# A change to a kernel

A Trainium2 kernel in Tile for eight cores. Each change is traced through the code before it is run; then its result is given, and at the end why.

## The inputs

From the reference program:

~~~python
D_MODEL = 1024
BATCH = 1
SEQ = 256
DEPTH = 2
GRID_W = 64
CTX_LEN = 256
NA_HEADS = 8
NA_HEAD_DIM = 64
NA_KH = 8
NA_KW = 16
NA_W = NA_HEADS * NA_HEAD_DIM
MLA_HEADS = 8
MLA_NOPE = 64
MLA_ROPE = 32
MLA_V = 64
MLA_Q_LORA = 256
MLA_KV_LORA = 128
MLA_OUT_W = MLA_HEADS * MLA_V
ROPE_THETA = 10000.0
Q_BLOCK = 128
MIX_W = NA_W + MLA_OUT_W
IN_COLS = 3 * NA_W + MLA_Q_LORA + MLA_KV_LORA + MLA_ROPE
SPLITS = [NA_W, 2 * NA_W, 3 * NA_W, 3 * NA_W + MLA_Q_LORA, 3 * NA_W + MLA_Q_LORA + MLA_KV_LORA]
POOL_WINDOWS = (2, 4, 8, 16)
POOL_GROUPS = len(POOL_WINDOWS)
POOL_GROUP = D_MODEL // POOL_GROUPS
FFN_DIM = 2816
N_EXPERTS = 8
TOP_K = 2
EXPERT_DIM = 3584
N_ATTN_LAYERS = (DEPTH + 1) // 2
N_POOL_LAYERS = DEPTH // 2
DEEPNORM_ALPHA = (2 * DEPTH) ** 0.25
DEEPNORM_BETA = (8 * DEPTH) ** -0.25
LN_EPS = 1e-5
RMS_EPS = 1e-6
kernel_name = 'hybrid_na_mla_pool_moe_trunk'
~~~

## The kernel

This version passes the check below. Parts that the changes do not touch are left out, as marked.

~~~python
import numpy as np
import ml_dtypes
import concourse.bass as bass
from concourse import mybir
F32 = mybir.dt.float32
BF = mybir.dt.bfloat16
I32 = mybir.dt.int32
U32 = mybir.dt.uint32
ACT = mybir.ActivationFunctionType
ALU = mybir.AluOpType
AX = mybir.AxisListType
ALL = ("core_a", "core_b", "hbm")
GROUPS = [list(range(8))]
ALPHA = 4 ** 0.25
BIG = -1.0e30
def input_shard_spec():
    return {
        "c": (None, ALL),
        "c_ctx": (ALL,),
        "mod_w": (None, ALL, None),
        "na_rel_bias": (None, ALL, None, None),
        "mla_w_q_up": (None, None, ALL),
# ... lines 23 to 29 left out
    }
def _tables():
    t = np.arange(256)
    inv = 1.0 / (10000.0 ** (np.arange(8, dtype=np.float32) / np.float32(8)))
# ... lines 34 to 70 left out
    return tq, tk, fold, mask, cnt
def _norm_t(nc, i, ptiles, sums, pst, sb, ident, pT):
    p = ptiles[i]
    ri = sb([128, 1])
    nc.vector.reciprocal(ri[:], sums[i][:])
    nc.vector.tensor_scalar(out=p[:], in0=p[:], scalar1=ri[:], scalar2=None, op0=ALU.mult)
    ptp = pst([128, 4, 128], BF)
    for kt in range(4):
        nc.tensor.transpose(ptp[:, kt, :], p[:, 128 * kt:128 * kt + 128], ident[:])
    dst = pT[:, i // 2, :, 128 * (i % 2):128 * (i % 2) + 128]
    if i % 2:
        nc.scalar.copy(dst, ptp[:])
    else:
        nc.vector.tensor_copy(dst, ptp[:])
def kernel(tc, ins, outs):
# ... lines 86 to 89 left out
    ident_d = nc.inline_tensor(np.eye(128).astype(bf), name="ident")
    flip_d = nc.inline_tensor(np.ascontiguousarray(np.eye(128)[::-1]).astype(bf), name="flip")
# ... lines 92 to 94 left out
    mask_d = nc.inline_tensor(np.ascontiguousarray(mask_np).astype(bf), name="namask")
# ... lines 96 to 98 left out
    io8_d = nc.inline_tensor(np.tile(np.arange(8, dtype=np.float32), (16, 1)), name="io8")
    io256_d = nc.inline_tensor(np.arange(1, 257).astype(bf).reshape(1, 256), name="io256")
    io512_d = nc.inline_tensor(np.arange(1, 513, dtype=np.float32).reshape(1, 512), name="io512")
    with (
        tc.sbuf_pool(name="const", bufs=1) as cp,
        tc.sbuf_pool(name="bw", bufs=1) as bp,
        tc.sbuf_pool(name="work", bufs=1) as kp,
        tc.sbuf_pool(name="moe", bufs=3) as ep,
        tc.tile_pool(name="psb", bufs=1, space=bass.MemoryType.PSUM) as psb,
        tc.tile_pool(name="ps", bufs=4, space=bass.MemoryType.PSUM) as ps,
    ):
        pid = nc.partition_id()
        uid = [0]
        early = tc.sbuf_pool(name="early", bufs=1)
        wp = early.__enter__()
        cur = [wp]
        def sb(shape, dt=F32, pool=None, name=None):
            uid[0] += 1
            return (pool or cur[0]).tile(shape, dt, name=name or f"t{uid[0]}")
        def pst(shape, dt=F32):
            return ps.tile(shape, dt, name="g")
        mm = nc.tensor.matmul
        def gather(send, pat, recv, alltoall=False):
            with tc.collective(replica_groups=GROUPS, shared_outs=[recv], sems=1) as cc:
                (r,) = cc.sems
                kw = {"rearrange": pat} if alltoall else {"repeat": pat}
                inc = cc.remote_dma_broadcast_einops(recv, send, remote_sem=r, **kw)
                cc.wait_inc(r, inc, acquire=[recv])
# ... lines 127 to 131 left out
        m0 = wp.tile([128, 2048], BF, name="m0")
        ld(out=m0[:, 0:1024], in_=ins["mod_w"][0, :, 0:1024])
        ld(out=m0[:, 1024:2048], in_=ins["mod_w"][0, :, 1024:2048])
        xown = wp.tile([64, 1024], BF, name="xown")
        ld(out=xown[0:32, :], in_=ins["x"][0, bass.ds(pid * 32, 32), :])
        ld(out=xown[32:64, :], in_=ins["ctx"][0, bass.ds(pid * 32, 32), :])
        ident = cp.tile([128, 128], BF, name="ident_s")
# ... lines 139 to 142 left out
        wlat = wp.tile([128, 8, 416], BF, name="wlat")
        for h in range(2):
            ld(out=wlat[:, 4 * h:4 * h + 4, :], in_=w_in[:, 4 * h:4 * h + 4, 1536:1952])
        tkt = cp.tile([64, 64], F32, name="tkt")
        ld(out=tkt[:], in_=tk_d[bass.ds(pid, 1), :, :].rearrange("a p f -> p (a f)"))
        fold = cp.tile([64, 128], F32, name="fold_s")
        ld(out=fold[:], in_=fold_d[:])
        prow2 = sb([75, 128], BF)
        ld(out=prow2[72:74, :], in_=ins["mla_q_norm"].rearrange("l (k p) -> (l k) p", p=128))
        ld(out=prow2[74:75, :], in_=ins["mla_kv_norm"][:, :])
        for i, nm in enumerate(("ln1_g", "ln1_b", "ln2_g", "ln2_b")):
# ... lines 154 to 156 left out
        wts = {}
        def then(out_, in_):
            steps.append((ld, out_, in_))
        def release(n, after=None):
            if after is not None:
                jk = sb([1, 1], after.dtype, pool=kp)
                ld(out=jk[:], in_=after)
            for _ in range(n):
                if steps:
                    f, o_, i_ = steps.pop(0)
                    f(out=o_, in_=i_)
        xtok = wp.tile([128, 4, 1024], BF, name="xtok")
# ... lines 169 to 172 left out
        wna = wp.tile([128, 8, 3, 64], BF, name="wna")
        for j in range(3):
            then(wna[:, :, j, :], w_in[:, :, bass.ds(pid * 64 + 512 * j, 64)])
        wq = wp.tile([128, 2, 128], BF, name="wq")
        then(wq[:, :, 0:96], ins["mla_w_q_up"][0].rearrange("(k p) c -> p k c", p=128))
        wkv = wp.tile([128, 128], BF, name="wkv")
        then(wkv[:], ins["mla_w_kv_up"][0])
        tq = cp.tile([128, 256], F32, name="tq_s")
        then(tq[:], tq_d[:])
        namask = cp.tile([128, 2, 256], BF, name="namask_s")
        then(namask[:], mask_d[:])
        nab = wp.tile([128, 2, 256], BF, name="nab")
# ... lines 185 to 189 left out
        flip = cp.tile([128, 128], BF, name="flip_s")
        then(flip[:], flip_d[:])
        N_E1 = len(steps)
        m1 = wp.tile([128, 4096], BF, name="m1")
        m2 = wp.tile([128, 6144], BF, name="m2")
# ... lines 195 to 198 left out
        wo = bp.tile([128, 1024], BF, name="wo")
        for j in range(2):
            then(wo[64 * j:64 * j + 64, :], ins["attn_w_out"][0, bass.ds(pid * 64 + 512 * j, 64), :])
        fg = bp.tile([128, 8, 352], BF, name="fg")
        fu = bp.tile([128, 8, 352], BF, name="fu")
# ... lines 204 to 207 left out
        cnt = cp.tile([128, 128], F32, name="cnt_s")
        then(cnt[:], cnt_d[bass.ds(pid, 1), :, :].rearrange("a p f -> p (a f)"))
        fd = bp.tile([128, 3, 1024], BF, name="fd")
# ... lines 211 to 213 left out
        pw = bp.tile([128, 4, 2, 256], BF, name="pw")
        then(pw[:], ins["pool_w"][0].rearrange("g (k p) c -> p g k c", p=128))
        rw = bp.tile([128, 8, 8], BF, name="rw")
        then(rw[:], ins["moe_router"][0].rearrange("(k p) e -> p k e", p=128))
        tri = cp.tile([128, 128], BF, name="tri_s")
        then(tri[:], tri_d[:])
        id8 = cp.tile([8, 8], F32, name="id8_s")
        then(id8[:], id8_d[:])
        io8 = cp.tile([16, 8], F32, name="io8_s")
        then(io8[:], io8_d[:])
        io256 = cp.tile([128, 256], BF, name="io256_s")
        then(io256[:], io256_d[:].to_broadcast([128, 256]))
        io512 = cp.tile([128, 512], F32, name="io512_s")
        then(io512[:], io512_d[:].to_broadcast([128, 512]))
        lnr = cp.tile([128, 2, 128], BF, name="lnr")
        for i, nm in enumerate(("ln2_g", "ln2_b")):
            then(lnr[:, i, :], ins[nm][1:2, bass.ds(pid * 128, 128)].to_broadcast([128, 128]))
        grow, brow = lnr[:, 0, :], lnr[:, 1, :]
        N_Y = len(steps) - N_E1 - N_E2
        def load_expert(e):
            pool_e = lp if e in (3, 4) else ep
            wgu = pool_e.tile([128, 2, 8, 448], BF, name="wgu")
            wd = pool_e.tile([128, 4, 1024], BF, name="wd")
            wts[e] = (wgu, wd)
            nc.gpsimd.memset(wd[0:64, 3, :], 0.0)
            for i, nm in enumerate(("moe_w_gate", "moe_w_up")):
                src = ins[nm][0, e].rearrange("(k p) c -> p k c", p=128)
                for hf in range(2):
                    then(wgu[:, i, 4 * hf:4 * hf + 4, :], src[:, 4 * hf:4 * hf + 4, :])
            dsrc = ins["moe_w_down"][0, e]
            for t in range(3):
                then(wd[:, t, :], dsrc[128 * t:128 * t + 128, :])
            then(wd[64:128, 3, :], dsrc[384:448, :])
        ones = cp.tile([128, 128], BF, name="ones")
        nc.vector.memset(ones[:], 1.0)
        onesm = cp.tile([128, 3, 128], BF, name="onesm")
        for i, n in enumerate((1024, 256, 128)):
            nc.vector.memset(onesm[:, i, :], 1.0 / n)
        onesf = cp.tile([128, 8], F32, name="onesf")
        nc.vector.memset(onesf[:], 1.0)
        eps6 = cp.tile([128, 1], F32, name="eps6")
# ... lines 255 to 261 left out
        s4 = sb([128, 4], BF)
# ... lines 263 to 273 left out
        release(N_E1, after=e1r[0:1, 0, 0:1])
# ... lines 275 to 277 left out
        xo = kp.tile([128, 8, 64], BF, name="xo")
        nc.vector.tensor_copy(xo[:], pxo[:])
        pt1 = pst([128, 96], BF)
        nc.tensor.transpose(pt1[:], prow1[:], ident[0:96, 0:96])
        mb = sb([128, 96], pool=kp)
        nc.vector.tensor_copy(mb[:], pt1[:])
        for o in (8, 32, 56, 80):
            nc.vector.tensor_scalar(out=mb[:, o:o + 8], in0=mb[:, o:o + 8], scalar1=1.0, scalar2=None, op0=ALU.add)
        pt2 = pst([128, 76], BF)
        nc.tensor.transpose(pt2[:, 0:75], prow2[:], ident[0:75, 0:75])
        par = sb([128, 75], pool=kp)
        nc.vector.tensor_copy(par[:], pt2[:, 0:75])
        def lnp(i, l):
            return par[:, 16 * i + 8 * l:16 * i + 8 * l + 8]
        gqk = par[:, 72:75]
        wkr = wp.tile([128, 8, 64], BF, name="wkr")
        nc.gpsimd.tensor_copy(wkr[:, :, 0:32], wlat[:, :, 384:416])
        for g in range(2):
            for h in range(2):
# ... lines 297 to 300 left out
        nc.vector.tensor_tensor(md[:], md[:], mb[:, 0:16].unsqueeze(1).to_broadcast([128, 2, 16]), ALU.add)
        def bc(v, n=32):
            return v.unsqueeze(2).to_broadcast([128, 8, n])
        ho = sb([128, 8, 64])
        hhi = sb([128, 8, 64], BF)
        hlo = sb([128, 8, 64], BF)
        for s in range(2):
            sl = slice(32 * s, 32 * s + 32)
            nc.vector.tensor_tensor(ho[:, :, sl], xo[:, :, sl], bc(md[:, s, 8:16]), ALU.mult)
            nc.vector.tensor_tensor(ho[:, :, sl], ho[:, :, sl], bc(md[:, s, 0:8]), ALU.add)
            nc.scalar.copy(hhi[:, :, sl], ho[:, :, sl])
        for s in range(2):
            sl = slice(32 * s, 32 * s + 32)
            nc.vector.tensor_tensor(hlo[:, :, sl], ho[:, :, sl], hhi[:, :, sl], ALU.subtract)
        pq = pst([128, 2, 32])
        for m in range(2):
            for i, hh in enumerate((hhi, hlo)):
                for k in range(8):
                    mm(pq[:, m, :], lhsT=wlat[:, k, 128 * m:128 * m + 128], rhs=hh[:, k, 0:32],
                       start=(k == 0 and i == 0), stop=(k == 7 and i == 1))
        pkv = pst([128, 64])
        pkr = pst([64, 64])
        for i, hh in enumerate((hhi, hlo)):
            for k in range(8):
                mm(pkv[:], lhsT=wlat[:, k, 256:384], rhs=hh[:, k, :], start=(k == 0 and i == 0), stop=(k == 7 and i == 1))
        sq = sb([128, 128], BF)
        nc.scalar.activation(sq[:, 0:64], pq[:].rearrange("p a b -> p (a b)"), ACT.Square)
        nc.scalar.activation(sq[:, 64:128], pkv[:], ACT.Square)
        for i, hh in enumerate((hhi, hlo)):
            for k in range(8):
                mm(pkr[:], lhsT=wkr[:, k, :], rhs=hh[:, k, :], start=(k == 0 and i == 0), stop=(k == 7 and i == 1))
        pss = pst([128, 96])
        for m in range(2):
            mm(pss[:, 0:32], lhsT=onesm[:, 1, :], rhs=sq[:, 32 * m:32 * m + 32], start=(m == 0), stop=(m == 1))
        mm(pss[:, 32:96], lhsT=onesm[:, 2, :], rhs=sq[:, 64:128], start=True, stop=True)
        rs = sb([128, 96])
        nc.scalar.activation(rs[:], pss[:], ACT.Ln, bias=eps6[:])
        nc.scalar.activation(rs[:], rs[:], ACT.Exp, scale=-0.5)
        trk = sb([64, 64])
        nc.vector.tensor_tensor(trk[:], pkr[:], tkt[:], ALU.mult)
        lat = sb([128, 192])
        for m in range(2):
            nc.vector.scalar_tensor_tensor(lat[:, 32 * m:32 * m + 32], pq[:, m, :], gqk[:, m:m + 1], rs[:, 0:32], ALU.mult, ALU.mult)
        nc.vector.scalar_tensor_tensor(lat[:, 64:128], pkv[:], gqk[:, 2:3], rs[:, 32:96], ALU.mult, ALU.mult)
        pfold = pst([128, 64])
        mm(pfold[:], lhsT=fold[:], rhs=trk[:], start=True, stop=True)
        nc.scalar.copy(lat[:, 128:192], pfold[:])
        e2 = sb([128, 384], BF)
        nc.vector.tensor_copy(e2[:, 0:192], lat[:])
        nc.vector.tensor_tensor(e2[:, 192:384], lat[:], e2[:, 0:192], ALU.subtract)
        xT = wp.tile([128, 8, 512], BF, name="xT")
        for t in range(4):
# ... lines 353 to 359 left out
        hT = wp.tile([128, 8, 512], BF, name="hT")
        lg = sb([128, 8, 384], BF)
        gather(e2[:], "R p f -> S p R f", lg[:])
        release(N_E2, after=lg[0:1, 0, 0:1])
        for s in range(2):
            for k in range(8):
                sl = slice(256 * (1 - s), 256 * (1 - s) + 256)
                if k % 4 == 3:
                    nc.scalar.activation(hT[:, k, sl], xT[:, k, sl], ACT.Identity,
                                         scale=md[:, s, 8 + k:9 + k], bias=md[:, s, k:k + 1])
                else:
                    nc.vector.tensor_scalar(out=hT[:, k, sl], in0=xT[:, k, sl], scalar1=md[:, s, 8 + k:9 + k],
                                            scalar2=md[:, s, k:k + 1], op0=ALU.mult, op1=ALU.add)
        for g in range(2):
            for h in range(2):
                nc.vector.tensor_copy(wq[:, :, 96 + 16 * g + 8 * h:104 + 16 * g + 8 * h],
                                      wq[:, :, 64 + 16 * g + 8 * (1 - h):72 + 16 * g + 8 * (1 - h)])
        pqa = pst([64, 256])
        for k in range(8):
            mm(pqa[:], lhsT=wna[:, k, 0, :], rhs=hT[:, k, 256:512], start=(k == 0), stop=(k == 7))
        qa = sb([64, 256], BF)
        nc.scalar.mul(qa[:], pqa[:], 0.125)
        pka = pst([64, 512])
        for k in range(8):
            mm(pka[:], lhsT=wna[:, k, 1, :], rhs=hT[:, k, :], start=(k == 0), stop=(k == 7))
        ka = sb([64, 512], BF)
        nc.vector.tensor_copy(ka[:], pka[:])
        scs = psb.tile([128, 4, 512], F32, name="yps")
        for t in range(2):
            mm(scs[:, t, :], lhsT=qa[:, 128 * t:128 * t + 128], rhs=ka[:], start=True, stop=False)
            mm(scs[:, t, 256:512], lhsT=flip[:], rhs=nab[:, t, :], start=False, stop=False)
            mm(scs[:, t, 256:512], lhsT=ident[:], rhs=namask[:, t, :], start=False, stop=True)
        pqm = pst([128, 256])
        n = 0
        for k in range(2):
            for o in (0, 192):
                mm(pqm[:].rearrange("p (r t) -> p r t", r=8), lhsT=wq[:, k, :], rhs=lg[:, :, o + 32 * k:o + 32 * k + 32],
                   start=(n == 0), stop=(n == 3))
                n += 1
        pkn = pst([64, 512])
        for i, o in enumerate((64, 256)):
            mm(pkn[:].rearrange("p (r t) -> p r t", r=8), lhsT=wkv[:, 0:64], rhs=lg[:, :, o:o + 64], start=(i == 0), stop=(i == 1))
        qf = sb([128, 256])
        nc.vector.tensor_tensor(qf[:], pqm[:], tq[:], ALU.mult)
        qhi = sb([128, 256], BF)
        nc.vector.tensor_copy(qhi[:], qf[:])
        qlo = sb([128, 256], BF)
        nc.vector.tensor_tensor(qlo[:], qf[:], qhi[:], ALU.subtract)
        khi = sb([128, 512], BF)
        klo = sb([128, 512], BF)
        nc.gpsimd.tensor_copy(khi[64:128, :].rearrange("p (r t) -> p r t", r=8), lg[64:128, :, 128:192])
        nc.gpsimd.tensor_copy(klo[64:128, :].rearrange("p (r t) -> p r t", r=8), lg[64:128, :, 320:384])
        nc.scalar.copy(khi[0:64, :], pkn[:])
        nc.vector.tensor_tensor(klo[0:64, :], pkn[:], khi[0:64, :], ALU.subtract)
        pva = pst([128, 4, 64])
        for t in range(4):
            for k in range(8):
                mm(pva[:, t, :], lhsT=hT[:, k, 128 * t:128 * t + 128], rhs=wna[:, k, 2, :], start=(k == 0), stop=(k == 7))
        for t in range(2):
            sl = slice(128 * t, 128 * t + 128)
            mm(scs[:, 2 + t, :], lhsT=qhi[:, sl], rhs=khi[:], start=True, stop=False)
            mm(scs[:, 2 + t, :], lhsT=qlo[:, sl], rhs=khi[:], start=False, stop=False)
            mm(scs[:, 2 + t, :], lhsT=qhi[:, sl], rhs=klo[:], start=False, stop=True)
        pvb = pst([128, 4, 64])
        for t in range(8):
            b = 64 * (t % 2)
            mm(pvb[b:b + 64, t // 2, :], lhsT=lg[:, t, 64:128], rhs=wkv[:, 64:128], start=True, stop=True)
        pr = pst([128, 80, 4])
        for b in range(80):
            wsrc = m1[:, 128 * b:128 * b + 128] if b < 32 else m2[:, 128 * (b - 32):128 * (b - 32) + 128]
            mm(pr[:, b, :], lhsT=wsrc, rhs=s4[:], start=True, stop=True)
        pT = sb([128, 2, 4, 256], BF)
        va = sb([128, 4, 64], BF)
        vb = sb([128, 4, 64], BF)
        ptiles, sums = [], []
        for i in range(4):
            nm = sb([128, 1])
            nc.vector.tensor_reduce(nm[:], scs[:, i, :], AX.X, ALU.max, negate=True)
            p = sb([128, 512], BF)
            ssum = sb([128, 1])
            nc.scalar.activation(p[:], scs[:, i, :], ACT.Exp, bias=nm[:], accum_out=ssum[:])
            if i == 0:
                nc.scalar.copy(va[:], pva[:])
            if i == 1:
                nc.scalar.copy(vb[:], pvb[:])
            ptiles.append(p)
            sums.append(ssum)
            if i:
                _norm_t(nc, i - 1, ptiles, sums, pst, sb, ident, pT)
        _norm_t(nc, 3, ptiles, sums, pst, sb, ident, pT)
        po = pst([128, 256])
        for h, v in enumerate((va, vb)):
            for kt in range(4):
                mm(po[64 * h:64 * h + 64, :], lhsT=v[:, kt, :], rhs=pT[:, h, kt, :], start=(kt == 0), stop=(kt == 3))
        oT = sb([128, 256], BF, pool=kp)
        nc.vector.tensor_copy(oT[:], po[:])
        prS = sb([128, 80])
        nc.scalar.copy(prS[:], pr[:, :, 2])
        e1b = sb([128, 80])
        nc.vector.tensor_tensor(e1b[:], pr[:, :, 0], prS[:], ALU.add)
        e1br = sb([128, 8, 80])
        gather(e1b[:], "R p f -> S p R f", e1br[:])
        mv = sb([128, 80], pool=kp)
        def modv(l, ch):
            o = ch * 8 - 16 if l == 0 else 32 + ch * 8
            return mv[:, o:o + 8]
        def rs_send(yps):
            ya = [cur[0].tile([128, 8, 4, 32], BF, name=f"ysend{h}") for h in range(2)]
            yr_ = [cur[0].tile([128, 8, 128], BF, name=f"yrecv{h}") for h in range(2)]
            for h in range(2):
                src = yps[:, 4 * h:4 * h + 4, :].rearrange("p f (d t) -> p f d t", d=8)
                dst = ya[h][:].rearrange("p d f t -> p f d t")
                if h:
                    nc.scalar.copy(dst, src)
                else:
                    nc.vector.tensor_copy(dst, src)
            with tc.collective(replica_groups=GROUPS, shared_outs=[yr_[0][:], yr_[1][:]], sems=1) as cc:
                (r,) = cc.sems
                inc = 0
                for h in range(2):
                    inc += cc.remote_dma_broadcast_einops(yr_[h][:], ya[h][:].rearrange("p d f t -> p d (f t)"), remote_sem=r,
                                                          rearrange="R P S F -> S P R F")
                cc.wait_inc(r, inc, acquire=[yr_[0][:], yr_[1][:]])
            return yr_
        def rs_sum(yr_):
            py = pst([128, 8, 32])
            for h in range(2):
                for r in range(8):
                    mm(py[:, 4 * h:4 * h + 4, :].rearrange("p f t -> p (f t)"), lhsT=ident[:], rhs=yr_[h][:, r, :], start=(r == 0), stop=(r == 7))
            return py
        def fuse(gain, beta, sc, sh):
            gb = sb([128, 2, 8], pool=kp)
            nc.gpsimd.tensor_tensor(gb[:, 0, :], gain, sc, ALU.mult)
            nc.gpsimd.tensor_tensor(gb[:, 1, :], beta, sc, ALU.mult)
            nc.gpsimd.tensor_tensor(gb[:, 1, :], gb[:, 1, :], sh, ALU.add)
            return gb
        def layernorm(xa, py, gv, gain, beta, gb, dst):
            r = sb([128, 8, 32], name="ln_r")
            nc.vector.tensor_tensor(r[:], py[:], bc(gv), ALU.mult)
            nc.vector.tensor_tensor(r[:], r[:], xa, ALU.add)
            r2 = sb([128, 8, 2, 32], BF, name="ln_r2")
            nc.scalar.activation(r2[:, :, 1, :], r[:], ACT.Square)
            nc.vector.tensor_copy(r2[:, :, 0, :], r[:])
            pstat = pst([128, 2, 32])
            for k in range(8):
                mm(pstat[:], lhsT=onesm[:, 0, :], rhs=r2[:, k, :, :], start=(k == 0), stop=(k == 7))
            st = sb([128, 32], name="ln_st")
            nc.scalar.activation(st[:], pstat[:, 0, :], ACT.Square)
            var = sb([128, 32], name="ln_var")
            nc.vector.scalar_tensor_tensor(var[:], pstat[:, 1, :], 1e-5, st[:], ALU.add, ALU.subtract)
            nc.scalar.activation(var[:], var[:], ACT.Ln)
            nc.scalar.activation(var[:], var[:], ACT.Exp, scale=-0.5)
            mean = pstat[:, 0, :].unsqueeze(1).to_broadcast([128, 8, 32])
            rstd = var[:].unsqueeze(1).to_broadcast([128, 8, 32])
            rg = sb([128, 8, 32], name="ln_rg")
            nc.vector.tensor_tensor(r[:], r[:], mean, ALU.subtract)
            nc.vector.tensor_tensor(rg[:], r[:], bc(gb[:, 0, :]), ALU.mult)
            nc.vector.tensor_tensor(rg[:], rg[:], rstd, ALU.mult)
            nc.vector.tensor_tensor(dst, rg[:], bc(gb[:, 1, :]), ALU.add)
            xn = sb([128, 8, 32], pool=kp)
            nc.gpsimd.tensor_tensor(xn[:], r[:], rstd, ALU.mult)
            nc.gpsimd.tensor_tensor(xn[:], xn[:], bc(gain), ALU.mult)
            nc.gpsimd.tensor_tensor(xn[:], xn[:], bc(beta), ALU.add)
            nc.gpsimd.tensor_scalar(out=xn[:], in0=xn[:], scalar1=ALPHA, scalar2=None, op0=ALU.mult)
            return xn
        yps = psb.tile([128, 8, 256], F32, name="yps")
        for f in range(8):
            mm(yps[:, f, :], lhsT=wo[:, 128 * f:128 * f + 128], rhs=oT[:], start=True, stop=True)
        xa0 = sb([128, 8, 32], pool=kp)
        nc.gpsimd.tensor_scalar(out=xa0[:], in0=xo[:, :, 0:32], scalar1=ALPHA, scalar2=None, op0=ALU.mult)
        nc.vector.tensor_reduce(mv[:], e1br[:].rearrange("p r f -> p f r"), AX.X, ALU.add)
        nc.vector.tensor_tensor(mv[:], mv[:], mb[:, 16:96], ALU.add)
        early.__exit__(None, None, None)
        late = tc.sbuf_pool(name="late", bufs=2, reuse_waits="tile")
        lp = late.__enter__()
        mid = tc.sbuf_pool(name="mid", bufs=1, reuse_waits="tile")
        cur[0] = mid.__enter__()
        yr0 = rs_send(yps)
        for e in range(3):
            load_expert(e)
        release(N_Y + 2, after=yr0[0][0:1, 0, 0:1])
        gb0 = fuse(lnp(0, 0), lnp(1, 0), modv(0, 4), modv(0, 3))
        gb1 = fuse(lnp(2, 0), lnp(3, 0), modv(1, 1), modv(1, 0))
        gb2 = fuse(lnp(0, 1), lnp(1, 1), modv(1, 4), modv(1, 3))
        gps = sb([128, 8], pool=kp)
        nc.gpsimd.tensor_tensor(gps[:], modv(1, 2), par[:, 64:72], ALU.mult)
        g2o = kp.tile([128, 1], F32, name="g2o")
        nc.gpsimd.tensor_copy(g2o[:], modv(1, 5)[:, bass.ds(pid, 1)])
        h1 = sb([128, 8, 32], BF)
        xa1 = layernorm(xa0[:], rs_sum(yr0), modv(0, 2), lnp(0, 0), lnp(1, 0), gb0, h1[:])
        nc.scalar.preload_act_table_set("silu_and_others")
        h1g = sb([128, 8, 256], BF)
        gather(h1[:].rearrange("p f t -> p (f t)"), "R p f -> S p R f", h1g[:])
        release(9, after=h1g[0:1, 0, 0:1])
        hv = h1g[:].rearrange("p r (f t) -> p f r t", f=8)
        hid = sb([128, 3, 256], BF)
        for c in range(3):
            rows = 128 if c < 2 else 96
            pgu = pst([128, 2, 256])
            for i, w in enumerate((fg, fu)):
                for k in range(8):
                    mm(pgu[0:rows, i, :].rearrange("p (r t) -> p r t", r=8), lhsT=w[:, k, 128 * c:128 * c + rows], rhs=hv[:, k, :, :],
# ... lines 562 to 566 left out
        yps = psb.tile([128, 8, 256], F32, name="yps")
        for f in range(8):
            for c in range(3):
                rows = 128 if c < 2 else 96
                mm(yps[:, f, :], lhsT=fd[0:rows, c, 128 * f:128 * f + 128], rhs=hid[0:rows, c, :], start=(c == 0), stop=(c == 2))
        yr1 = rs_send(yps)
        release(5, after=yr1[0][0:1, 0, 0:1])
        hx = sb([128, 8, 48])
        xa2 = layernorm(xa1[:], rs_sum(yr1), modv(0, 5), lnp(2, 0), lnp(3, 0), gb1, hx[:, :, 8:40])
        e6 = sb([128, 8, 16], BF)
        nc.scalar.copy(e6[:, :, 0:8], hx[:, :, 8:16])
        nc.vector.tensor_copy(e6[:, :, 8:16], hx[:, :, 32:40])
        hal = sb([128, 10, 128], BF)
        nc.vector.memset(hal[:, 0, :], 0.0)
        nc.vector.memset(hal[:, 9, :], 0.0)
        gather(e6[:].rearrange("p f t -> p (f t)"), "R p f -> S p R f", hal[:, 1:9, :])
        release(4, after=hal[0:1, 1, 0:1])
        hal4 = hal[:].rearrange("p s (f t) -> p s f t", f=8)
        nc.vector.tensor_copy(hx[:, :, 0:8], hal4[:, bass.ds(pid, 1), :, 8:16].rearrange("p a f t -> p (a f) t"))
        nc.scalar.copy(hx[:, :, 40:48], hal4[:, bass.ds(pid + 2, 1), :, 0:8].rearrange("p a f t -> p (a f) t"))
        sw = [sb([128, 8, 48]) for _ in range(4)]
        nc.vector.tensor_tensor(sw[0][:, :, 0:47], hx[:, :, 0:47], hx[:, :, 1:48], ALU.add)
        nc.vector.tensor_tensor(sw[1][:, 2:8, 0:45], sw[0][:, 2:8, 0:45], sw[0][:, 2:8, 2:47], ALU.add)
        nc.vector.tensor_tensor(sw[2][:, 4:8, 0:41], sw[1][:, 4:8, 0:41], sw[1][:, 4:8, 4:45], ALU.add)
# ... lines 591 to 596 left out
        nc.vector.tensor_tensor(mix[:], av[:], hx[:, :, 8:40], ALU.subtract)
        py = pst([128, 8, 32])
        for g in range(4):
            for o in range(2):
                for k in range(2):
                    mm(py[:, 2 * g + o, :], lhsT=pw[:, g, k, 128 * o:128 * o + 128], rhs=mix[:, 2 * g + k, :], start=(k == 0), stop=(k == 1))
        h2 = sb([128, 8, 32])
        ax2 = layernorm(xa2[:], py, gps[:], lnp(0, 1), lnp(1, 1), gb2, h2[:])
        h2h = sb([128, 8, 32], BF, pool=kp)
        nc.scalar.copy(h2h[:], h2[:])
        h2l = sb([128, 8, 32], BF, pool=kp)
        nc.vector.tensor_tensor(h2l[:], h2[:], h2h[:], ALU.subtract)
        for e in (3, 4):
            load_expert(e)
# ... lines 611 to 648 left out
        for i in range(2):
            nc.vector.tensor_tensor(eq[:, i, :, :], io8[:].unsqueeze(1).to_broadcast([16, 2, 8]),
                                    tif[:, :, i:i + 1].to_broadcast([16, 2, 8]), ALU.is_equal)
        nc.vector.tensor_scalar(out=w12[:, :, 0:1], in0=w12[:, :, 1:2], scalar1=1.0, scalar2=None, op0=ALU.add)
        nc.vector.reciprocal(w12[:, :, 0:1], w12[:, :, 0:1])
        nc.vector.tensor_tensor(w12[:, :, 1:2], w12[:, :, 1:2], w12[:, :, 0:1], ALU.mult)
        gts = sb([16, 2, 8])
        for i in range(2):
            nc.vector.tensor_tensor(eq[:, i, :, :], eq[:, i, :, :], w12[:, :, i:i + 1].to_broadcast([16, 2, 8]), ALU.mult)
        nc.vector.tensor_tensor(gts[:], eq[:, 0, :, :], eq[:, 1, :, :], ALU.add)
        h2t = mp.tile([128, 2, 1024], BF, name="h2t", bufs=1)
        gal = mp.tile([128, 2, 8], F32, name="gal", bufs=1)
        ax2r = mp.tile([128, 8, 32], F32, name="ax2r", bufs=1)
        with tc.collective(replica_groups=GROUPS, shared_outs=[h2t[:], gal[:], ax2r[:]], sems=3) as cc:
            r0, r1, r2 = cc.sems
            i0 = cc.remote_dma_broadcast_einops(h2t[:], h2s[:], remote_sem=r0, repeat="R p j f -> S (R p) j f")
            i1 = cc.remote_dma_broadcast_einops(gal[:], gts[:], remote_sem=r1, repeat="R p j e -> S (R p) j e")
            cc.wait_inc(r0, i0, acquire=[h2t[:]])
            cc.wait_inc(r1, i1, acquire=[gal[:]])
            i2 = cc.remote_dma_broadcast_einops(ax2r[:], ax2[:], remote_sem=r2, rearrange="R p S t -> S p R t")
            cc.wait_inc(r2, i2, acquire=[ax2r[:]])
        release(100, after=h2t[0:1, 0, 0:1])
        msk = sb([128, 16], BF)
        nc.vector.tensor_scalar(out=msk[:], in0=gal[:].rearrange("p j e -> p (j e)"), scalar1=0.0, scalar2=None, op0=ALU.is_gt)
        prk = pst([128, 24])
        mm(prk[:, 16:24], lhsT=ones[:], rhs=msk[:, 0:8], start=True, stop=False)
        mm(prk[:, 16:24], lhsT=ones[:], rhs=msk[:, 8:16], start=False, stop=True)
        mm(prk[:, 0:8], lhsT=tri[:], rhs=msk[:, 0:8], start=True, stop=True)
# ... lines 677 to 694 left out
        yps = psb.tile([128, 8, 256], F32, name="yps")
# ... lines 696 to 698 left out
        ysl = mp.tile([128, 8, 768], BF, name="ysl", bufs=1)
        hse = [mp.tile([128, 8, 256], BF, name=f"hse{b}", bufs=1) for b in range(2)]
        hid2 = [mp.tile([128, 4, 256], BF, name=f"hid2{b}", bufs=1) for b in range(2)]
        sel = [mp.tile([128, 2, 256], BF, name=f"sel{b}", bufs=1) for b in range(2)]
        sil = [mp.tile([128, 256], BF, name=f"sil{b}", bufs=1) for b in range(2)]
        for b in range(2):
            nc.gpsimd.memset(hid2[b][0:64, 3, :], 0.0)
        ET = mybir.EngineType
        why = "counts of 256 tokens"
        def rload(ap, eng, lo, hi):
            return nc.values_load(ap, engines=[eng], min_val=lo, max_val=hi, skip_runtime_bounds_check_because=why)
        def gather_e(e):
            n_pe = rload(cnti[0:1, e:e + 1], ET.PE, 1, 256)
            n_act = rload(cnti[0:1, e:e + 1], ET.Activation, 1, 256)
            spe = nc.tensor.shape_register(e)
            nc.tensor.move_shape([spe], [[(1, n_pe)]])
            sac = nc.scalar.shape_register(e)
            nc.scalar.move_shape([sac], [[(1, n_act), (256, 2)]])
            st = sel[e % 2]
            for j in range(2):
                nc.vector.tensor_scalar(out=st[:, j, :], in0=io256[:], scalar1=rks[:, 8 * j + e:8 * j + e + 1], scalar2=None, op0=ALU.is_equal)
            for b in range(4):
                for f in range(2):
                    for j in range(2):
                        mm(pgu[b][:, f, :].shape_from_register(spe), lhsT=h2t[:, j, 256 * b + 128 * f:256 * b + 128 * f + 128],
                           rhs=st[:, j, :].shape_from_register(spe), start=(j == 0), stop=(j == 1))
                nc.scalar.activation(hse[e % 2][:, 2 * b:2 * b + 2, :].shape_from_register(sac), pgu[b][:].shape_from_register(sac), ACT.Copy)
            return spe
        def gate_up(e, spe):
            for c in range(4):
                lo, c0 = (0, 128 * c) if c < 3 else (64, 320)
                for i in range(2):
                    for k in range(8):
                        mm(pgu[c][:, i, :].shape_from_register(spe), lhsT=wts[e][0][:, i, k, c0:c0 + 128],
                           rhs=hse[e % 2][:, k, :].shape_from_register(spe), start=(k == 0), stop=(k == 7))
                s = sil[c % 2]
                nc.scalar.activation(s[lo:128, :], pgu[c][lo:128, 0, :], ACT.Silu)
                nc.vector.tensor_tensor(hid2[e % 2][lo:128, c, :], s[lo:128, :], pgu[c][lo:128, 1, :], ALU.mult)
        def down(e, spe):
            for f in range(8):
                for c in range(4):
                    mm(yps[:, f, :].shape_from_register(spe), lhsT=wts[e][1][:, c, 128 * f:128 * f + 128],
                       rhs=hid2[e % 2][:, c, :].shape_from_register(spe), start=(c == 0), stop=(c == 3))
            if e == 0:
                o_d = o_a = 0
            else:
                o_d = rload(offi[0:1, e:e + 1], ET.DVE, 0, 512)
                o_a = rload(offi[0:1, e:e + 1], ET.Activation, 0, 512)
            nc.vector.tensor_copy(ysl[:, 0:4, bass.ds(o_d, 256)], yps[:, 0:4, :])
            nc.scalar.copy(ysl[:, 4:8, bass.ds(o_a, 256)], yps[:, 4:8, :])
        sp = {0: gather_e(0)}
        for e in range(8):
            gate_up(e, sp[e])
            if e + 1 < 8:
                sp[e + 1] = gather_e(e + 1)
            down(e, sp[e])
            if e == 0:
                pr2 = sb([128, 2, 4])
                nc.vector.tensor_reduce(pr2[:, :, 0:1], pos[:], AX.X, ALU.max)
                nc.vector.tensor_reduce(pr2[:, :, 1:2], pos[:], AX.X, ALU.add)
                nc.vector.tensor_tensor(pr2[:, :, 1:2], pr2[:, :, 1:2], pr2[:, :, 0:1], ALU.subtract)
                gq = sb([128, 2, 8])
# ... lines 761 to 765 left out
                gsl = mp.tile([128, 2, 512], BF, name="gsl", bufs=1)
                gs2 = mp.tile([128, 2, 512], BF, name="gs2", bufs=1)
# ... lines 768 to 778 left out
        gm = mp.tile([128, 4, 256], BF, name="gm", bufs=1)
# ... lines 780 to 786 left out
        yT = mp.tile([128, 4, 128], BF, name="yT", bufs=1)
# ... lines 788 to 819 left out
        rstd = sb([128, 2])
# ... lines 821 to 828 left out
        xr = mp.tile([128, 2, 8, 128], BF, name="xr", bufs=1)
# ... lines 830 to 834 left out
~~~

## The check

Each version is built for the chip and then run in the instruction-level simulator with its race detector on. The run must end, and the outputs must be finite and agree with the reference within bounds. A version can fail by a data race, a semaphore race, a deadlock, NaN or inf, wrong values, a read of memory that it has not written, or a refusal by the build. The simulator fills memory that was never written with NaN and refuses most reads of bytes that still belong to an earlier tile. Tile gives a tile its slot at its first write; tiles of one tag take their slots in the order in which the code first writes them, while other ready work may be reordered; a deadlock over slots is found when the kernel is built.

## Change 1, to the kernel above

~~~diff
--- before.py
+++ after.py
@@ -106,6 +106,7 @@
         tc.sbuf_pool(name="moe", bufs=3) as ep,
         tc.tile_pool(name="psb", bufs=1, space=bass.MemoryType.PSUM) as psb,
         tc.tile_pool(name="ps", bufs=4, space=bass.MemoryType.PSUM) as ps,
+        tc.manual_schedule(engines={mybir.EngineType.SP, mybir.EngineType.Activation, mybir.EngineType.DVE, mybir.EngineType.PE}),
     ):
         pid = nc.partition_id()
         uid = [0]
@@ -281,12 +282,9 @@
         nc.tensor.transpose(pt1[:], prow1[:], ident[0:96, 0:96])
         mb = sb([128, 96], pool=kp)
         nc.vector.tensor_copy(mb[:], pt1[:])
-        for o in (8, 32, 56, 80):
-            nc.vector.tensor_scalar(out=mb[:, o:o + 8], in0=mb[:, o:o + 8], scalar1=1.0, scalar2=None, op0=ALU.add)
-        pt2 = pst([128, 76], BF)
-        nc.tensor.transpose(pt2[:, 0:75], prow2[:], ident[0:75, 0:75])
+        mb3 = mb[:].rearrange("p (c k) -> p c k", k=8)[:, 1::3, :]
+        nc.vector.tensor_scalar(out=mb3, in0=mb3, scalar1=1.0, scalar2=None, op0=ALU.add)
         par = sb([128, 75], pool=kp)
-        nc.vector.tensor_copy(par[:], pt2[:, 0:75])
         def lnp(i, l):
             return par[:, 16 * i + 8 * l:16 * i + 8 * l + 8]
         gqk = par[:, 72:75]
@@ -312,23 +310,25 @@
         for s in range(2):
             sl = slice(32 * s, 32 * s + 32)
             nc.vector.tensor_tensor(hlo[:, :, sl], ho[:, :, sl], hhi[:, :, sl], ALU.subtract)
-        pq = pst([128, 2, 32])
-        for m in range(2):
-            for i, hh in enumerate((hhi, hlo)):
+        plat = psb.tile([128, 4, 512], F32, name="yps")
+        pq = plat[:, 0:2, 0:32]
+        pkv = plat[:, 2, 0:64]
+        pkr = plat[0:64, 3, 0:64]
+        pt2 = pst([128, 76], BF)
+        nc.tensor.transpose(pt2[:, 0:75], prow2[:], ident[0:75, 0:75])
+        nc.vector.tensor_copy(par[:], pt2[:, 0:75])
+        for i, hh in enumerate((hhi, hlo)):
+            for m in range(2):
                 for k in range(8):
                     mm(pq[:, m, :], lhsT=wlat[:, k, 128 * m:128 * m + 128], rhs=hh[:, k, 0:32],
                        start=(k == 0 and i == 0), stop=(k == 7 and i == 1))
-        pkv = pst([128, 64])
-        pkr = pst([64, 64])
-        for i, hh in enumerate((hhi, hlo)):
             for k in range(8):
-                mm(pkv[:], lhsT=wlat[:, k, 256:384], rhs=hh[:, k, :], start=(k == 0 and i == 0), stop=(k == 7 and i == 1))
+                mm(pkv, lhsT=wlat[:, k, 256:384], rhs=hh[:, k, :], start=(k == 0 and i == 0), stop=(k == 7 and i == 1))
+            for k in range(8):
+                mm(pkr, lhsT=wkr[:, k, :], rhs=hh[:, k, :], start=(k == 0 and i == 0), stop=(k == 7 and i == 1))
         sq = sb([128, 128], BF)
-        nc.scalar.activation(sq[:, 0:64], pq[:].rearrange("p a b -> p (a b)"), ACT.Square)
-        nc.scalar.activation(sq[:, 64:128], pkv[:], ACT.Square)
-        for i, hh in enumerate((hhi, hlo)):
-            for k in range(8):
-                mm(pkr[:], lhsT=wkr[:, k, :], rhs=hh[:, k, :], start=(k == 0 and i == 0), stop=(k == 7 and i == 1))
+        nc.scalar.activation(sq[:, 0:64].rearrange("p (m t) -> p m t", m=2), pq, ACT.Square)
+        nc.scalar.activation(sq[:, 64:128], pkv, ACT.Square)
         pss = pst([128, 96])
         for m in range(2):
             mm(pss[:, 0:32], lhsT=onesm[:, 1, :], rhs=sq[:, 32 * m:32 * m + 32], start=(m == 0), stop=(m == 1))
@@ -337,14 +337,14 @@
         nc.scalar.activation(rs[:], pss[:], ACT.Ln, bias=eps6[:])
         nc.scalar.activation(rs[:], rs[:], ACT.Exp, scale=-0.5)
         trk = sb([64, 64])
-        nc.vector.tensor_tensor(trk[:], pkr[:], tkt[:], ALU.mult)
+        nc.vector.tensor_tensor(trk[:], pkr, tkt[:], ALU.mult)
         lat = sb([128, 192])
-        for m in range(2):
-            nc.vector.scalar_tensor_tensor(lat[:, 32 * m:32 * m + 32], pq[:, m, :], gqk[:, m:m + 1], rs[:, 0:32], ALU.mult, ALU.mult)
-        nc.vector.scalar_tensor_tensor(lat[:, 64:128], pkv[:], gqk[:, 2:3], rs[:, 32:96], ALU.mult, ALU.mult)
         pfold = pst([128, 64])
         mm(pfold[:], lhsT=fold[:], rhs=trk[:], start=True, stop=True)
         nc.scalar.copy(lat[:, 128:192], pfold[:])
+        for m in range(2):
+            nc.vector.scalar_tensor_tensor(lat[:, 32 * m:32 * m + 32], pq[:, m, :], gqk[:, m:m + 1], rs[:, 0:32], ALU.mult, ALU.mult)
+        nc.vector.scalar_tensor_tensor(lat[:, 64:128], pkv, gqk[:, 2:3], rs[:, 32:96], ALU.mult, ALU.mult)
         e2 = sb([128, 384], BF)
         nc.vector.tensor_copy(e2[:, 0:192], lat[:])
         nc.vector.tensor_tensor(e2[:, 192:384], lat[:], e2[:, 0:192], ALU.subtract)
@@ -372,23 +372,18 @@
                                             scalar2=md[:, s, k:k + 1], op0=ALU.mult, op1=ALU.add)
         for g in range(2):
             for h in range(2):
-                nc.vector.tensor_copy(wq[:, :, 96 + 16 * g + 8 * h:104 + 16 * g + 8 * h],
+                nc.gpsimd.tensor_copy(wq[:, :, 96 + 16 * g + 8 * h:104 + 16 * g + 8 * h],
                                       wq[:, :, 64 + 16 * g + 8 * (1 - h):72 + 16 * g + 8 * (1 - h)])
         pqa = pst([64, 256])
         for k in range(8):
             mm(pqa[:], lhsT=wna[:, k, 0, :], rhs=hT[:, k, 256:512], start=(k == 0), stop=(k == 7))
-        qa = sb([64, 256], BF)
-        nc.scalar.mul(qa[:], pqa[:], 0.125)
         pka = pst([64, 512])
         for k in range(8):
             mm(pka[:], lhsT=wna[:, k, 1, :], rhs=hT[:, k, :], start=(k == 0), stop=(k == 7))
+        qa = sb([64, 256], BF)
+        nc.scalar.mul(qa[:], pqa[:], 0.125)
         ka = sb([64, 512], BF)
         nc.vector.tensor_copy(ka[:], pka[:])
-        scs = psb.tile([128, 4, 512], F32, name="yps")
-        for t in range(2):
-            mm(scs[:, t, :], lhsT=qa[:, 128 * t:128 * t + 128], rhs=ka[:], start=True, stop=False)
-            mm(scs[:, t, 256:512], lhsT=flip[:], rhs=nab[:, t, :], start=False, stop=False)
-            mm(scs[:, t, 256:512], lhsT=ident[:], rhs=namask[:, t, :], start=False, stop=True)
         pqm = pst([128, 256])
         n = 0
         for k in range(2):
@@ -399,18 +394,23 @@
         pkn = pst([64, 512])
         for i, o in enumerate((64, 256)):
             mm(pkn[:].rearrange("p (r t) -> p r t", r=8), lhsT=wkv[:, 0:64], rhs=lg[:, :, o:o + 64], start=(i == 0), stop=(i == 1))
+        khi = sb([128, 512], BF)
+        klo = sb([128, 512], BF)
+        nc.gpsimd.tensor_copy(khi[64:128, :].rearrange("p (r t) -> p r t", r=8), lg[64:128, :, 128:192])
+        nc.gpsimd.tensor_copy(klo[64:128, :].rearrange("p (r t) -> p r t", r=8), lg[64:128, :, 320:384])
+        nc.scalar.copy(khi[0:64, :], pkn[:])
         qf = sb([128, 256])
         nc.vector.tensor_tensor(qf[:], pqm[:], tq[:], ALU.mult)
         qhi = sb([128, 256], BF)
         nc.vector.tensor_copy(qhi[:], qf[:])
         qlo = sb([128, 256], BF)
         nc.vector.tensor_tensor(qlo[:], qf[:], qhi[:], ALU.subtract)
-        khi = sb([128, 512], BF)
-        klo = sb([128, 512], BF)
-        nc.gpsimd.tensor_copy(khi[64:128, :].rearrange("p (r t) -> p r t", r=8), lg[64:128, :, 128:192])
-        nc.gpsimd.tensor_copy(klo[64:128, :].rearrange("p (r t) -> p r t", r=8), lg[64:128, :, 320:384])
-        nc.scalar.copy(khi[0:64, :], pkn[:])
         nc.vector.tensor_tensor(klo[0:64, :], pkn[:], khi[0:64, :], ALU.subtract)
+        scs = psb.tile([128, 4, 512], F32, name="yps")
+        for t in range(2):
+            mm(scs[:, t, :], lhsT=qa[:, 128 * t:128 * t + 128], rhs=ka[:], start=True, stop=False)
+            mm(scs[:, t, 256:512], lhsT=flip[:], rhs=nab[:, t, :], start=False, stop=False)
+            mm(scs[:, t, 256:512], lhsT=ident[:], rhs=namask[:, t, :], start=False, stop=True)
         pva = pst([128, 4, 64])
         for t in range(4):
             for k in range(8):
@@ -424,35 +424,63 @@
         for t in range(8):
             b = 64 * (t % 2)
             mm(pvb[b:b + 64, t // 2, :], lhsT=lg[:, t, 64:128], rhs=wkv[:, 64:128], start=True, stop=True)
-        pr = pst([128, 80, 4])
-        for b in range(80):
-            wsrc = m1[:, 128 * b:128 * b + 128] if b < 32 else m2[:, 128 * (b - 32):128 * (b - 32) + 128]
-            mm(pr[:, b, :], lhsT=wsrc, rhs=s4[:], start=True, stop=True)
         pT = sb([128, 2, 4, 256], BF)
         va = sb([128, 4, 64], BF)
         vb = sb([128, 4, 64], BF)
-        ptiles, sums = [], []
-        for i in range(4):
-            nm = sb([128, 1])
-            nc.vector.tensor_reduce(nm[:], scs[:, i, :], AX.X, ALU.max, negate=True)
-            p = sb([128, 512], BF)
-            ssum = sb([128, 1])
-            nc.scalar.activation(p[:], scs[:, i, :], ACT.Exp, bias=nm[:], accum_out=ssum[:])
-            if i == 0:
-                nc.scalar.copy(va[:], pva[:])
-            if i == 1:
-                nc.scalar.copy(vb[:], pvb[:])
-            ptiles.append(p)
-            sums.append(ssum)
-            if i:
-                _norm_t(nc, i - 1, ptiles, sums, pst, sb, ident, pT)
-        _norm_t(nc, 3, ptiles, sums, pst, sb, ident, pT)
+        pb = [sb([128, 512], BF) for _ in range(4)]
+        nmx = [sb([128, 1]) for _ in range(4)]
+        ssum = [sb([128, 1]) for _ in range(4)]
         po = pst([128, 256])
-        for h, v in enumerate((va, vb)):
+        oT = sb([128, 256], BF, pool=kp)
+        def s_max(i):
+            nc.vector.tensor_reduce(nmx[i][:], scs[:, i, :], AX.X, ALU.max, negate=True)
+        def s_exp(i):
+            nc.scalar.activation(pb[i][:], scs[:, i, :], ACT.Exp, bias=nmx[i][:], accum_out=ssum[i][:])
+        def s_norm(i):
+            nc.vector.reciprocal(ssum[i][:], ssum[i][:])
+            nc.vector.tensor_scalar(out=pb[i][:], in0=pb[i][:], scalar1=ssum[i][:], scalar2=None, op0=ALU.mult)
+        def s_trans(i, eng):
+            ptp = pst([128, 4, 128], BF)
             for kt in range(4):
-                mm(po[64 * h:64 * h + 64, :], lhsT=v[:, kt, :], rhs=pT[:, h, kt, :], start=(kt == 0), stop=(kt == 3))
-        oT = sb([128, 256], BF, pool=kp)
-        nc.vector.tensor_copy(oT[:], po[:])
+                nc.tensor.transpose(ptp[:, kt, :], pb[i][:, 128 * kt:128 * kt + 128], ident[:])
+            dst = pT[:, i // 2, :, 128 * (i % 2):128 * (i % 2) + 128]
+            if eng == "act":
+                nc.scalar.copy(dst, ptp[:])
+            else:
+                nc.vector.tensor_copy(dst, ptp[:])
+        def s_pv(h):
+            v = (va, vb)[h]
+            sl = slice(64 * h, 64 * h + 64)
+            for kt in range(4):
+                mm(po[sl, :], lhsT=v[:, kt, :], rhs=pT[:, h, kt, :], start=(kt == 0), stop=(kt == 3))
+        s_max(0)
+        s_exp(0)
+        s_max(1)
+        s_exp(1)
+        nc.scalar.copy(va[:], pva[:])
+        s_norm(0)
+        s_max(2)
+        s_trans(0, "dve")
+        s_norm(1)
+        s_exp(2)
+        nc.scalar.copy(vb[:], pvb[:])
+        s_max(3)
+        s_trans(1, "act")
+        s_exp(3)
+        s_norm(2)
+        s_trans(2, "dve")
+        s_norm(3)
+        s_pv(0)
+        pr = pst([128, 80, 4])
+        for b in range(40):
+            wsrc = m1[:, 128 * b:128 * b + 128] if b < 32 else m2[:, 128 * (b - 32):128 * (b - 32) + 128]
+            mm(pr[:, b, :], lhsT=wsrc, rhs=s4[:], start=True, stop=True)
+        s_trans(3, "act")
+        nc.vector.tensor_copy(oT[0:64, :], po[0:64, :])
+        for b in range(40, 80):
+            mm(pr[:, b, :], lhsT=m2[:, 128 * (b - 32):128 * (b - 32) + 128], rhs=s4[:], start=True, stop=True)
+        s_pv(1)
+        nc.vector.tensor_copy(oT[64:128, :], po[64:128, :])
         prS = sb([128, 80])
         nc.scalar.copy(prS[:], pr[:, :, 2])
         e1b = sb([128, 80])
@@ -517,24 +545,25 @@
             nc.vector.tensor_tensor(rg[:], rg[:], rstd, ALU.mult)
             nc.vector.tensor_tensor(dst, rg[:], bc(gb[:, 1, :]), ALU.add)
             xn = sb([128, 8, 32], pool=kp)
-            nc.gpsimd.tensor_tensor(xn[:], r[:], rstd, ALU.mult)
-            nc.gpsimd.tensor_tensor(xn[:], xn[:], bc(gain), ALU.mult)
-            nc.gpsimd.tensor_tensor(xn[:], xn[:], bc(beta), ALU.add)
-            nc.gpsimd.tensor_scalar(out=xn[:], in0=xn[:], scalar1=ALPHA, scalar2=None, op0=ALU.mult)
-            return xn
+            def rest():
+                nc.gpsimd.tensor_tensor(xn[:], r[:], rstd, ALU.mult)
+                nc.gpsimd.tensor_tensor(xn[:], xn[:], bc(gain), ALU.mult)
+                nc.gpsimd.tensor_tensor(xn[:], xn[:], bc(beta), ALU.add)
+                nc.gpsimd.tensor_scalar(out=xn[:], in0=xn[:], scalar1=ALPHA, scalar2=None, op0=ALU.mult)
+            return xn, rest
         yps = psb.tile([128, 8, 256], F32, name="yps")
         for f in range(8):
             mm(yps[:, f, :], lhsT=wo[:, 128 * f:128 * f + 128], rhs=oT[:], start=True, stop=True)
         xa0 = sb([128, 8, 32], pool=kp)
         nc.gpsimd.tensor_scalar(out=xa0[:], in0=xo[:, :, 0:32], scalar1=ALPHA, scalar2=None, op0=ALU.mult)
-        nc.vector.tensor_reduce(mv[:], e1br[:].rearrange("p r f -> p f r"), AX.X, ALU.add)
-        nc.vector.tensor_tensor(mv[:], mv[:], mb[:, 16:96], ALU.add)
         early.__exit__(None, None, None)
         late = tc.sbuf_pool(name="late", bufs=2, reuse_waits="tile")
         lp = late.__enter__()
         mid = tc.sbuf_pool(name="mid", bufs=1, reuse_waits="tile")
         cur[0] = mid.__enter__()
         yr0 = rs_send(yps)
+        nc.vector.tensor_reduce(mv[:], e1br[:].rearrange("p r f -> p f r"), AX.X, ALU.add)
+        nc.vector.tensor_tensor(mv[:], mv[:], mb[:, 16:96], ALU.add)
         for e in range(3):
             load_expert(e)
         release(N_Y + 2, after=yr0[0][0:1, 0, 0:1])
@@ -546,10 +575,11 @@
         g2o = kp.tile([128, 1], F32, name="g2o")
         nc.gpsimd.tensor_copy(g2o[:], modv(1, 5)[:, bass.ds(pid, 1)])
         h1 = sb([128, 8, 32], BF)
-        xa1 = layernorm(xa0[:], rs_sum(yr0), modv(0, 2), lnp(0, 0), lnp(1, 0), gb0, h1[:])
+        xa1, rest1 = layernorm(xa0[:], rs_sum(yr0), modv(0, 2), lnp(0, 0), lnp(1, 0), gb0, h1[:])
         nc.scalar.preload_act_table_set("silu_and_others")
         h1g = sb([128, 8, 256], BF)
         gather(h1[:].rearrange("p f t -> p (f t)"), "R p f -> S p R f", h1g[:])
+        rest1()
         release(9, after=h1g[0:1, 0, 0:1])
         hv = h1g[:].rearrange("p r (f t) -> p f r t", f=8)
         hid = sb([128, 3, 256], BF)
@@ -572,7 +602,7 @@
         yr1 = rs_send(yps)
         release(5, after=yr1[0][0:1, 0, 0:1])
         hx = sb([128, 8, 48])
-        xa2 = layernorm(xa1[:], rs_sum(yr1), modv(0, 5), lnp(2, 0), lnp(3, 0), gb1, hx[:, :, 8:40])
+        xa2, rest2 = layernorm(xa1[:], rs_sum(yr1), modv(0, 5), lnp(2, 0), lnp(3, 0), gb1, hx[:, :, 8:40])
         e6 = sb([128, 8, 16], BF)
         nc.scalar.copy(e6[:, :, 0:8], hx[:, :, 8:16])
         nc.vector.tensor_copy(e6[:, :, 8:16], hx[:, :, 32:40])
@@ -580,6 +610,7 @@
         nc.vector.memset(hal[:, 0, :], 0.0)
         nc.vector.memset(hal[:, 9, :], 0.0)
         gather(e6[:].rearrange("p f t -> p (f t)"), "R p f -> S p R f", hal[:, 1:9, :])
+        rest2()
         release(4, after=hal[0:1, 1, 0:1])
         hal4 = hal[:].rearrange("p s (f t) -> p s f t", f=8)
         nc.vector.tensor_copy(hx[:, :, 0:8], hal4[:, bass.ds(pid, 1), :, 8:16].rearrange("p a f t -> p (a f) t"))
@@ -601,7 +632,7 @@
                 for k in range(2):
                     mm(py[:, 2 * g + o, :], lhsT=pw[:, g, k, 128 * o:128 * o + 128], rhs=mix[:, 2 * g + k, :], start=(k == 0), stop=(k == 1))
         h2 = sb([128, 8, 32])
-        ax2 = layernorm(xa2[:], py, gps[:], lnp(0, 1), lnp(1, 1), gb2, h2[:])
+        ax2, rest3 = layernorm(xa2[:], py, gps[:], lnp(0, 1), lnp(1, 1), gb2, h2[:])
         h2h = sb([128, 8, 32], BF, pool=kp)
         nc.scalar.copy(h2h[:], h2[:])
         h2l = sb([128, 8, 32], BF, pool=kp)
@@ -652,6 +683,7 @@
         nc.vector.tensor_scalar(out=w12[:, :, 0:1], in0=w12[:, :, 1:2], scalar1=1.0, scalar2=None, op0=ALU.add)
         nc.vector.reciprocal(w12[:, :, 0:1], w12[:, :, 0:1])
         nc.vector.tensor_tensor(w12[:, :, 1:2], w12[:, :, 1:2], w12[:, :, 0:1], ALU.mult)
+        nc.scalar.preload_act_table_set("silu_and_others")
         gts = sb([16, 2, 8])
         for i in range(2):
             nc.vector.tensor_tensor(eq[:, i, :, :], eq[:, i, :, :], w12[:, :, i:i + 1].to_broadcast([16, 2, 8]), ALU.mult)
@@ -665,6 +697,7 @@
             i1 = cc.remote_dma_broadcast_einops(gal[:], gts[:], remote_sem=r1, repeat="R p j e -> S (R p) j e")
             cc.wait_inc(r0, i0, acquire=[h2t[:]])
             cc.wait_inc(r1, i1, acquire=[gal[:]])
+            rest3()
             i2 = cc.remote_dma_broadcast_einops(ax2r[:], ax2[:], remote_sem=r2, rearrange="R p S t -> S p R t")
             cc.wait_inc(r2, i2, acquire=[ax2r[:]])
         release(100, after=h2t[0:1, 0, 0:1])
@@ -734,11 +767,12 @@
                 s = sil[c % 2]
                 nc.scalar.activation(s[lo:128, :], pgu[c][lo:128, 0, :], ACT.Silu)
                 nc.vector.tensor_tensor(hid2[e % 2][lo:128, c, :], s[lo:128, :], pgu[c][lo:128, 1, :], ALU.mult)
-        def down(e, spe):
+        def down(e, spe, part):
             for f in range(8):
-                for c in range(4):
+                for c in ((0, 1, 2), (3,))[part]:
                     mm(yps[:, f, :].shape_from_register(spe), lhsT=wts[e][1][:, c, 128 * f:128 * f + 128],
-                       rhs=hid2[e % 2][:, c, :].shape_from_register(spe), start=(c == 0), stop=(c == 3))
+                       rhs=hid2[e % 2][:, c, :].shape_from_register(spe), start=(c == 0 and f % 2 == 0), stop=(c == 3), skip_group_check=True)
+        def y_out(e):
             if e == 0:
                 o_d = o_a = 0
             else:
@@ -749,9 +783,13 @@
         sp = {0: gather_e(0)}
         for e in range(8):
             gate_up(e, sp[e])
+            if e == 7:
+                nc.scalar.preload_act_table_set("natural_log_exp_and_others")
+            down(e, sp[e], 0)
             if e + 1 < 8:
                 sp[e + 1] = gather_e(e + 1)
-            down(e, sp[e])
+            down(e, sp[e], 1)
+            y_out(e)
             if e == 0:
                 pr2 = sb([128, 2, 4])
                 nc.vector.tensor_reduce(pr2[:, :, 0:1], pos[:], AX.X, ALU.max)
~~~

### Trace

1. The hunks, in the diff's order.
   - `tc.manual_schedule` fixes the written order of SP, Activation, DVE and PE. GpSimd is not in the set.
   - `mb3` replaces four column adds. `pt2` and the write of `par` move down.
   - `plat` takes tag `yps` and holds `pq`, `pkv` and `pkr`. The latent loops are reordered, and the `lat` products move after `pfold`.
   - The `wq` copies go to GpSimd. `qa`, `khi` and the first `scs` matmuls move.
   - Softmax becomes explicit stages. `pr` is split 40/40 and `po` is copied in halves.
   - `layernorm` returns a deferred `rest`. The `mv` reduce moves past `early.__exit__` and `rs_send`.
   - Two activation-table preloads are added. `down` splits into c = 0..2 and c = 3, with new start flags.

2. Does `mb3` touch the same columns? 96 columns make 12 chunks of 8, and `1::3` picks chunks 1, 4, 7 and 10, which start at 8, 32, 56 and 80. These are the old offsets.
   `par` is now written after `pt2`. The `lnp` and `gqk` definitions only slice it, and the first printed data read is `gqk[:, m:m + 1]` in `lat`, after the copy.

3. `plat` is `[128, 4, 512]` fp32, so each second index is one 2 KiB bank: `pq` m=0 bank 0, m=1 bank 1, `pkv` bank 2, `pkr` bank 3.
   Four groups are now open at once over `hhi` and `hlo`. Could one start clear another's bits? The Trainium skill's PSUM page limits a clearing flag to the output's own bank and quadrants, so separate banks keep the sums apart.
   Each group starts at i=0, k=0 and stops at i=1, k=7. The Square output is viewed `[128, 2, 32]`, matching `pq`. DVE reads one PSUM tensor per product: `pkr` with `tkt`, `pq` with `rs`.

4. Can fixed order deadlock on tag `yps`, which has one slot? `plat`'s last reads are the `lat` products, written long before `scs`. The last `scs` reads are `s_max(3)` and `s_exp(3)`, before `yps` for `wo`. Each successor's predecessor is read earlier in every fixed queue.

5. Tag `g` has four slots. The attention tiles are first written as `pqa`, `pka`, `pqm`, `pkn`, `pva`, `pvb`, `ptp0`, `ptp1`, `ptp2`, `po`, `pr`, `ptp3`.
   `pva` needs `pqa`, read by `qa` earlier. `pvb` needs `pka`, read by `ka`. `ptp0` and `ptp1` need `pqm` and `pkn`, read by `qf`, `khi` and `klo`. `ptp2` follows the `va` copy and `po` follows the `vb` copy. `pr` and `ptp3` take slots whose last reads are written earlier.
   `po` has its `pst` call early but takes its slot at `s_pv(0)`. The space is sufficient without a backward wait.

6. Softmax queues. DVE runs max0, max1, norm0, max2, copy0, norm1, max3, norm2, copy2, norm3. ACT runs exp0, exp1, va, exp2, vb, copy1, exp3, copy3. PE runs trans0, trans1, trans2, pv0, `pr` 0..39, trans3, `pr` 40..79, pv1.
   `s_pv(0)` needs copies 0 and 1 and `va`, all earlier. `s_pv(1)` needs copies 2 and 3 and `vb`. `ssum` is inverted in place after its exp and read only as the scale.
   For `pr`, b = 40 reads `m2` columns 1024..1151 and b = 79 reads 6016..6143, within 6144.

7. Does the half read of `po` collide with pv1? DVE reads partitions 0..63 while PE writes 64..127, which are different quadrants. The PSUM page says those may share a bank. The second half's clearing flag also leaves the first half alone.

8. The new GpSimd operands are `wq` in SBUF, with source columns 64..95 and destination 96..127, so no PSUM access arises. `khi` and `klo` halves keep the same producers, and `klo[0:64]` still follows `khi[0:64]`.

9. `down`: f = 0 and 1 share a bank of `yps`. At f=0, c=0 the start clears that bank. At f=1, c=0 there is no start, so its cleared bits make it overwrite; c = 1 and 2 then add.
   `gather_e(e + 1)` intervenes and writes `pgu`, allocated separately from `yps`, then c=3 adds with stop. The trip at e=7 skips the gather and the last matmul still adds. Pairs 2/3, 4/5 and 6/7 behave alike.
   `y_out(e)` is written before `down(e+1, ..., 0)`, so the overwrite has a reader to wait for. The unwritten tail columns depend on omitted lines 696 to 698; the new flags do not alter which columns are written.

10. The deferred residuals. `rest1` reads `ln_r` and `ln_var` before the second `layernorm` writes those tags, and `rest2` precedes the third. `xn` is in `kp`. `rest3` is written before `i2`, which sends `ax2`.
    Do `r` and `var` of the third call still own their bytes there? The opening of `mp` and any closing of `mid` lie in omitted lines 611 to 648, so this is not settled by printed code.

11. `e1br = sb([128, 8, 80])` is made while `cur[0]` is `early`, and its reduce is now after `early.__exit__`. Does `ysend0` overwrite it first? A tile's release depends on all its accessors, the later reduce included, and the new pools carry `reuse_waits="tile"`.
    A cycle would need `ysend0` on `e1br`'s bytes, since DVE copies `ysend0` before the reduce. `late` precedes `mid` with 2 × (14336 + 8192) = 45056 bytes. `e1br` is created after `m1`, `m2`, `xT`, `hT`, `xtok` and `wlat`, which alone exceed 50000 bytes. With stacked placement `ysend0`, at about 45056, falls on older tiles.
    Placement is inferred, so this remains the main exposure.

12. Preloads: silu follows the printed layernorm and router uses, and the log/exp preload at e=7 follows the last Silu. Copy serves `y_out` in every set, per the Trainium skill's ScalarE page.

13. The latent banks, softmax queues and split down-projection close on printed lines. The riskiest access is `e1br` after its pool's exit, closed by the accessor-based release together with `reuse_waits="tile"`. `rest3` is the second, through unseen lines. No certain fault follows, so the forecast is a narrow pass. A failure would most likely be a stale-tile read or a slot cycle at these two places.

Verdict before the run: it passes the check (chance of passing: 54 in 100).

### Result

The version deadlocked.

~~~text
concourse.bass_interp.DeadlockException: Deadlock detected!
Tile wd_1447 (needed by I-1448, InstMemset from kernel.py::239) is waiting for a slot of tag 'wd' (without tag= or offset=, a tile's tag is its name) of pool 'moe' (bufs=3); all of that tag's slots are held by wd_741, wd_744, wd_747.
If the tiles on a line above must be live at the same time, raise bufs= for their tag or give some of them another tag.
Core 0, ins I-720, BassTilePoolBoundary (release boundary of pool early) from kernel.py::559 deadlocked waiting for instruction I-738, InstTensorReduce from kernel.py::565 to complete in instruction I-720
Core 0, ins I-720, BassTilePoolBoundary (release boundary of pool early) from kernel.py::559 deadlocked waiting for instruction I-2705, BassTileRelease from test.py::544 to start in instruction I-720
Core 0, ins I-721, BassTilePoolBoundary (alloc boundary of pool late) from kernel.py::561 deadlocked waiting for instruction I-720, BassTilePoolBoundary (release boundary of pool early) from kernel.py::559 to start in instruction I-721
Core 0, ins I-724, BassTilePoolBoundary (alloc boundary of pool mid) from kernel.py::563 deadlocked waiting for instruction I-720, BassTilePoolBoundary (release boundary of pool early) from kernel.py::559 to start in instruction I-724
Core 0, ins I-731, InstTensorCopy from kernel.py::503 deadlocked waiting for instruction I-724, BassTilePoolBoundary (alloc boundary of pool mid) from kernel.py::563 to complete in instruction I-731
Core 0, ins I-732, InstTensorCopy from kernel.py::501 deadlocked waiting for instruction I-731, InstTensorCopy from kernel.py::503 to complete in instruction I-732
Core 0, ins I-732, InstTensorCopy from kernel.py::501 deadlocked waiting for instruction I-724, BassTilePoolBoundary (alloc boundary of pool mid) from kernel.py::563 to complete in instruction I-732
[cut]
~~~

## Why change 1 failed

Another version passed the same check. Against the failing version:

~~~diff
--- before.py
+++ after.py
@@ -485,7 +485,7 @@
         nc.scalar.copy(prS[:], pr[:, :, 2])
         e1b = sb([128, 80])
         nc.vector.tensor_tensor(e1b[:], pr[:, :, 0], prS[:], ALU.add)
-        e1br = sb([128, 8, 80])
+        e1br = sb([128, 8, 80], pool=kp)
         gather(e1b[:], "R p f -> S p R f", e1br[:])
         mv = sb([128, 80], pool=kp)
         def modv(l, ch):
~~~

The cycle runs through the pool boundary. `e1br = sb([128, 8, 80])` is allocated while `cur[0]` is `early`. Change 1 moved its only printed compute reader, `nc.vector.tensor_reduce(mv[:], e1br[:]...)`, to after `early.__exit__`, the opening of `late` and `mid`, and `yr0 = rs_send(yps)`.

By the message, the release boundary of `early` (I-720) waits for that reduce (I-738). The alloc boundaries of `late` (I-721) and `mid` (I-724) wait for I-720. The `ysend` copies in `rs_send` (I-731, I-732) wait for I-724.

The `ysend0` copy, `nc.vector.tensor_copy(dst, src)`, stands before the reduce on DVE, and `manual_schedule` keeps DVE in written order. So the reduce waits behind that copy, which closes the cycle. The printed part of the message does not show what I-738 waits for; this link rests on the fixed DVE order and on the one-line repair, which takes away I-720's wait for the reduce and passed. The line about tag `wd`, whose three `moe` slots are held, is likely a consequence: later work stalls and nothing is freed.

The deciding rule, that the release boundary of `early` waits for a read of its tile written after the pool's exit, comes from the message. Fixed DVE order comes from the added line. `pool=kp` in the repair moves `e1br` to a pool that stays open, so I-720 no longer depends on the reduce. That cures the cycle.

On a chip. The build stops while the instructions are being ordered, so no program exists and nothing reaches a chip.

The trace in hindsight. Step 11 went wrong. It found the right buffer and the right order, then let `ysend0` "on e1br's bytes" be the condition for a cycle, and estimated placement from 45056 bytes. The message shows boundaries of whole pools: I-724 waits for I-720 and I-720 for the reduce, and no line names shared bytes. `reuse_waits="tile"` was read as a per-tile wait, and the boundaries of the pools were not considered; step 13 then named it as the closing line.

The printed order `early.__exit__`, `mid.__enter__()`, `rs_send(yps)`, reduce, with DVE in `manual_schedule`, gives the loop once the boundary is taken to wait for the reduce, which the message shows and the trace did not consider. In the previous kernel the reduce stood before the exit.

Step 4 also checked only the PSUM tag `yps` for fixed-order cycles, not the pool boundaries. Step 10's `rest3` doubt is no fault as far as the check shows: the repair does not touch it and that version passed.

To carry over. When a fixed schedule is added and a read is moved past its pool's exit, check whether any instruction earlier on the reader's engine writes a tile of a pool opened after that exit on bytes of the released pool; that pool's boundary can wait for the read whatever the byte placement of the single tiles.
